# A change to a kernel

A Trainium2 kernel in raw Bass. Each change is traced through the code before it is run; then its result is given, and at the end why.

## The inputs

From the reference program:

~~~python
D_MODEL = 1024
BATCH = 1
SEQ = 256
DEPTH = 1
GRID_W = 64
NA_HEADS = 8
NA_HEAD_DIM = 64
NA_WIN_ROWS_MAX = 8
NA_WIN_COLS = 16
NA_WIDTH = NA_HEADS * NA_HEAD_DIM
MLA_HEADS = 8
MLA_Q_RANK = 256
MLA_KV_RANK = 128
MLA_NOPE_DIM = 64
MLA_ROPE_DIM = 32
MLA_V_DIM = 64
MLA_QK_DIM = MLA_NOPE_DIM + MLA_ROPE_DIM
MLA_WIDTH = MLA_HEADS * MLA_V_DIM
ROPE_THETA = 10000.0
ATTN_BLOCK = 128
IN_SPLITS = (NA_WIDTH, NA_WIDTH, NA_WIDTH, MLA_Q_RANK, MLA_KV_RANK, MLA_ROPE_DIM, D_MODEL, D_MODEL)
IN_COLS = 3 * NA_WIDTH + MLA_Q_RANK + MLA_KV_RANK + MLA_ROPE_DIM + 2 * D_MODEL
N_EXPERTS = 64
TOP_K = 8
N_GROUPS = 8
TOPK_GROUPS = 4
EXPERT_FF = 256
SHARED_FF = 256
ROUTED_SCALE = 2.5
MOE_CHUNK = 128
EPS = 1e-6
NEG_BIG = -1e30
DEPTH_2 = 2
CTX_LEN = 256
CHUNK = 128
A_HEADS = 4
A_HEAD_DIM = 128
A_W = A_HEADS * A_HEAD_DIM
B_GROUPS = 4
B_GROUP_DIM = 128
B_W = B_GROUPS * B_GROUP_DIM
AB_IN = 3 * A_W + 2 * B_W
AB_OUT = A_W + B_W
C_HEADS = 16
C_KV_HEADS = 4
C_HEAD_DIM = 64
def setup_inputs(seed=0):
    out = dict(first_inputs(seed))
    for name, value in second_inputs(seed + 1).items():
        if name != "x":
            out[name + "_2"] = value
    return out
def setup_inputs(seed=0):
    import zlib
    import numpy as np
    out = dict(_drawn_inputs(seed))
    spreads = {}
    factors = {'g_norm1': 8.0,
     'g_na_q': 8.0,
     'g_na_k': 8.0,
     'na_rpb': 8.0,
     'g_q_lat': 8.0,
     'w_uq': 3.748,
     'g_kv_lat': 8.0,
     'g_mla_q': 8.0,
     'g_mla_k': 8.0,
     'ctx_2': 4.189,
     'norm_g_2': 7.477,
     'ada_b_2': 3.0,
     'v_norm_g_2': 8.0,
     'spatial_b_2': 8.0,
     'sink_logit_2': 8.0,
     'final_g_2': 2.884}
    for name, (base, spread) in spreads.items():
        noise = np.random.default_rng([zlib.crc32(name.encode()), seed]).standard_normal(out[name].shape)
        drawn = base * np.exp(spread * noise) if base else spread * noise
        out[name] = __import__('jax').numpy.asarray(drawn.astype(out[name].dtype))
    for name, factor in factors.items():
        out[name] = (out[name] * factor).astype(out[name].dtype)
    return out
~~~

## The kernel

This version passes the check below. Parts that the changes do not touch are left out, as marked.

~~~python
from contextlib import ExitStack
import numpy as np
import concourse.bass as bass
from concourse import mybir
ALU = mybir.AluOpType
ACT = mybir.ActivationFunctionType
F32 = mybir.dt.float32
BF16 = mybir.dt.bfloat16
F32R = mybir.dt.float32r
I32 = mybir.dt.int32
U32 = mybir.dt.uint32
AXX = mybir.AxisListType.X
P = 128
D = 1024
KT = D // P
T = 256
TT = T // P
# ... lines 18 to 49 left out
    at, out = 0, []
# ... lines 51 to 85 left out
EPS = 1e-6
# ... lines 87 to 90 left out
HALVES = [(r + 16) % 32 for r in range(32)]
# ... lines 92 to 98 stand in the diff
                b2=48, vg=4, fg=8, ebias=64, sink=16)
def offsets(widths):
    at, out = 0, {}
# ... lines 102 to 105 left out
C_AT, C_W = offsets(C_WIDTHS)
# ... lines 107 to 113 stand in the diff
            return ctx.enter_context(nc.sbuf_tensor(name, shape, dt))
        sems = {}
        def S(name):
            if name not in sems:
                sems[name] = ctx.enter_context(nc.semaphore(name))
            return sems[name]
        ring = sb("ring", [P, RING, SLAB])
        xT = sb("resid", [P, 2, KT, T])
        hT = sb("hT", [P, KT, 2 * T])
# ... lines 123 to 127 left out
        quarters = sb("quarters", [P, 256])
# ... lines 129 to 131 left out
        ones = sb("ones", [P, P])
        rstd = sb("rstd", [P, 512])
        stat = sb("stat", [P, 512])
        with nc.sbuf_tensor("halves", [P, 2, 2, 1024], F32R) as halves:
            pass
        arena = sb("arena", [P, ARENA])
        def ar(at, n, *dims, parts=P, lo=0):
            v = arena[lo:lo + parts, at:at + n]
            if len(dims) == 2:
                v = v.rearrange("p (a b) -> p a b", a=dims[0])
            if len(dims) == 3:
                v = v.rearrange("p (a b c) -> p a b c", a=dims[0], b=dims[1])
            return v
        def cc(name, a=0, b=None):
            src, at = (cs, C_AT) if name in C_AT else (cs2, C2_AT)
            lo, hi = at[name]
            if src is cs2 and lo >= DFT_W:
                src, lo, hi = cs_late, lo - DFT_W, hi - DFT_W
            return src[:, lo + a:(hi if b is None else lo + b)]
        def vv(name, a=0, b=None):
            lo, hi = V_AT[name]
            return ve[:, lo + a:(hi if b is None else lo + b)]
        qk = ar(0, 2048, 8, 256)
        vna = ar(2048, 1024, 2, 512)
        lat = ar(3072, 1024, 4, 256)
        sgate = ar(4096, 4096, 16, 256)
        qm = ar(8192, 2048, 8, 256)
# ... lines 159 to 175 stand in the diff
        hid = conds[:, 256:512]
# ... lines 177 to 225 left out
        gmk = small[:, 656:672].rearrange("p (a b) -> p a b", a=2)
# ... lines 227 to 229 left out
        mask = small[:, 832:960].rearrange("p (a b) -> p a b", a=2)
        pos1 = small[:, 1224:1352].rearrange("p (a b) -> p a b", a=2)
        den = small[:, 1480:1484]
        mark = sb("mark", [1, 32])
# ... lines 234 to 240 stand in the diff
        zT = ar(0, 4096, 16, 256)
# ... lines 242 to 258 left out
        with nc.sbuf_tensor("bias_room", [P, 8 * RUN + 1024], F32) as bias_room:
            braw = bias_room[:, 0:8 * RUN].rearrange("p (a b) -> p a b", a=8)
            bmask = bias_room[:, 8 * RUN:8 * RUN + 1024].rearrange("p (a b) -> p a b", a=2)
        with nc.sbuf_tensor("yhalf", [P, 2, 1024], F32R) as yhalf:
# ... lines 263 to 276 left out
        def full(eng, name):
            b, n = place[name]
            eng.wait_ge(psum_full[b], n + 1)
        def done(eng, name):
            b, n = place[name]
            eng.wait_ge(psum_done[b], n + 1)
        def bk(name):
            return bank[place[name][0]]
        def emptied(ins, name):
            ins.then_inc(psum_done[place[name][0]], 1)
# ... lines 287 to 376 left out
        def ends(n, end):
            slab_end[n] = end
            let_go.append(n)
            if given:
                given[0].append(n)
# ... lines 382 to 420 left out
        def _(pe):
            mmul = nc.tensor.matmul
            def open_group(name, b):
                if uses[b]:
                    pe.wait_ge(psum_done[b], uses[b])
                place[name] = (b, uses[b])
                uses[b] += 1
                return bank[b]
            def close_group(ins, name):
                ins.then_inc(psum_full[place[name][0]], 1)
# ... lines 431 to 435 left out
            def take_slab(src):
                n = ask(src)
                return arrived(n), n
# ... lines 439 to 487 left out
            def eight(n):
                return ring[:, slot_of[n], :].rearrange("p (k c) -> p k c", k=8)
# ... lines 490 to 522 left out
            def pair_of_heads(kind):
                n_heads, head, nk = KINDS[kind]
# ... lines 525 to 531 stand in the diff
                            if nk == 256:
# ... lines 533 to 566 left out
            def early_attention():
                ops = dict(na=pair_of_heads("na"), mla=pair_of_heads("mla"))
                def scores(p):
                    kind, i = EARLY[p]
                    ops[kind][0](i)
                def values(p):
                    kind, i = EARLY[p]
                    ops[kind][2](i)
                scores(0)
                scores(1)
                for f in FIRST_FILL:
                    ada_slab(*f)
                for p, (kind, i) in enumerate(EARLY):
                    if p + 2 < len(EARLY):
                        scores(p + 2)
                    ops[kind][1](2 * i)
                    ops[kind][1](2 * i + 1)
                    for f in FILL[p]:
                        ada_slab(*f)
                    if p >= 1:
                        values(p - 1)
                values(7)
                ada_fold(2)
# ... lines 590 to 606 left out
            pe.wait_ge(S("constants_set"), 3)
            rms_sums("sum1", 0, 256, squared="sq1")
            pe.wait_ge(S("silu_c"), 1)
            in_at = {}
            def first_inputs(slab, t, ks):
                name = (f"qk{slab}", t)
                if slab not in in_at:
                    in_at[slab] = take_slab(("in", slab))[1]
# ... lines 615 to 629 stand in the diff
            ada_slab("ada1", 0)
# ... lines 631 to 656 left out
                leave_to_vector(i)
# ... lines 658 to 675 stand in the diff
                leave_to_vector(i)
# ... lines 677 to 695 left out
            rms_sums("sum_ql", 5, 256, tiles=2, src=lambda k: sqt[:, k, 0:256])
            pe.wait_ge(S("sq_kvl"), 1)
# ... lines 698 to 704 stand in the diff
            leave_to_vector(10)
# ... lines 706 to 728 stand in the diff
            ends(n, ("uv", 1))
            leave_to_vector(12)
# ... lines 731 to 786 stand in the diff
                wa, na = take_slab(("pna", half))
                wb, nb = take_slab(("pmla", half))
# ... lines 789 to 834 left out
                    mm = nc.tensor.transpose(o[:, P * k:P * k + P], rows[:, 4 * (g % 2) + k, (g // 2) * P:(g // 2) * P + P], cc("ident"))
# ... lines 836 to 872 left out
                    mm = nc.tensor.transpose(o[0:64, P * t:P * t + P], src[:, t, :], cc("ident"))
# ... lines 874 to 1086 left out
                    nc.tensor.transpose(o[:, P * f:P * f + P], hid[:, P * f:P * f + P], cc("ident"))
# ... lines 1088 to 1139 left out
                    nc.tensor.transpose(bank[6][:, P * f:P * f + P], hid[:, P * f:P * f + P], cc("ident"))
# ... lines 1141 to 1180 left out
                        mm = nc.tensor.transpose(o[:, at:at + P], acc[:, t, P * d:P * d + P], cc("ident"))
# ... lines 1182 to 1430 left out
        def _(pool):
            g = nc.gpsimd
            g.memset(silc[:], 0.0).then_inc(S("constants_set"), 1)
            g.memset(silc2[:], 0.0).then_inc(S("constants_set"), 1)
            g.memset(ones[:], 1.0).then_inc(S("constants_set"), 1)
            g.memset(last_ms[:, 2:3], EPS).then_inc(S("constants_set"), 1)
# ... lines 1437 to 1450 stand in the diff
                    r = braw[:, h, :]
# ... lines 1452 to 1456 left out
            def partial_sums(tag, side=0):
                lo, hi = T * side, T * side + T
                for k in range(1, KT - 1):
# ... lines 1460 to 1462 left out
                    g.tensor_tensor(hT[:, 0, lo:hi], hT[:, 0, lo:hi], hT[:, k, lo:hi], ALU.add).then_inc(S(tag + "_part"), 1)
            partial_sums("sq3c", side=1)
            pool.wait_ge(S("rstd_c"), 1)
            for k in range(KT):
                g.tensor_tensor(hT[:, k, T:2 * T], xT[:, 1, k, :], rstd[:, T:2 * T], ALU.mult).then_inc(S("h3c_scaled"), 1)
# ... lines 1468 to 1498 left out
                g.tensor_scalar(gdiag[:, k, :], cc("ident"), vv("fg", k, k + 1), None, ALU.mult).then_inc(S("gain_diag"), 1)
            partial_sums("sq5")
        @block.scalar
        def _(act):
            a = nc.scalar
            steps = [0]
            def link(ins):
                steps[0] += 1
                ins.then_inc(S("act_step"), 1)
                act.wait_ge(S("act_step"), steps[0])
# ... lines 1509 to 1523 left out
            def root(n, src, tag, cols, parts=P):
                which = "late" if tag in LATE else tag
                act.wait_ge(S(which + "_ms"), LATE.get(tag, n))
                a.activation(src[0:parts, 0:cols], src[0:parts, 0:cols], ACT.Sqrt).then_inc(S(which + "_rt"), 1)
            root(1, rstd, "n1", 256)
            def square(tag, k, side=0):
                a.activation(hT[:, k, T * side:T * side + T], xT[:, side, k, :], ACT.Square).then_inc(S(tag), 1)
            def shift(tag, k, by, side=0):
                act.wait_ge(S(tag + "_scaled"), k + 1)
                v = hT[:, k, T * side:T * side + T]
                a.activation(v, v, ACT.Identity, bias=by).then_inc(S(tag), 1)
            def load_table(f):
                a.activation(mark2[0:1, 0:1], ones[0:1, 0:1], f)
            for i in range(4):
# ... lines 1538 to 1544 stand in the diff
                    shift("h1", k, mod1[:, k:k + 1])
# ... lines 1546 to 1548 left out
            for s in range(4):
                for t in range(2):
# ... lines 1551 to 1572 stand in the diff
            a.activation(sqt[:, 0, 256:512], bk("kvl")[:, 0:256], ACT.Square).then_inc(S("sq_kvl"), 1)
            emptied(a.copy(lat[:, 2, :], bk("kvl")[:, 0:256]), "kvl")
# ... lines 1575 to 1623 stand in the diff
                for h in (2 * i, 2 * i + 1):
# ... lines 1625 to 1629 left out
                    for t in range(TT):
                        o = probs(kind, h)[:, nk * t:nk * t + nk]
                        src = bk((kind, "s", h))[:, 256 * t:256 * t + 256] if kind == "mla" else o
                        ins = a.activation(o, src, ACT.Exp, bias=att[:, h % 4, 2 + t:3 + t],
                                           scale=rq[:, 2 * h + t:2 * h + t + 1] if kind == "mla" else 1.0,
# ... lines 1635 to 1637 left out
                    else:
                        ins.then_inc(S(kind + "_exp"), 1)
            def turned(kind, i):
                for h in (2 * i, 2 * i + 1):
                    for j in range(KINDS[kind][2] // 256):
                        full(act, (kind, "t", h, j))
                        emptied(a.copy(turned_at(kind, h)[:, 512 * j:512 * j + 512], bk((kind, "t", h, j))[:, :]), (kind, "t", h, j))
            exponents(*EARLY[0])
            exponents(*EARLY[1])
            for p in range(8):
# ... lines 1648 to 1651 left out
                    ada_quarters(2)
# ... lines 1653 to 1659 stand in the diff
            root(1, rstd[:, T:2 * T], "n3c", T)
# ... lines 1661 to 1666 left out
            def first_part(g):
                full(act, ("tk", g))
                a.activation(halves[:, 0, g // 2, 512 * (g % 2):512 * (g % 2) + 512], bk(("tk", g))[:, :], ACT.Copy,
                             scale=row_rms[:, g // 2:g // 2 + 1]).then_inc(S("part_a"), 1)
            done(act, "rt")
            a.activation(small[:, 0:128], small[:, 0:128], ACT.Sigmoid).then_inc(S("scores"), 1)
# ... lines 1673 to 1846 left out
        def _(dve):
# ... lines 1848 to 1850 left out
            def link(ins):
                steps[0] += 1
                ins.then_inc(S("dve_step"), 1)
                dve.wait_ge(S("dve_step"), steps[0])
            def signal(name):
                signals[0] += 1
                v.tensor_copy(mark[0:1, signals[0]:signals[0] + 1], mark[0:1, 0:1]).then_inc(S(name), 1)
            def bc(ap, *dims):
                return bass.AP(ap.tensor, ap.offset, [list(ap.ap[0])] + [list(d) for d in dims])
# ... lines 1860 to 1867 left out
                    link(v.scalar_tensor_tensor(out=gs[:, i:i + 2, 0], in0=mod1[:, 8 + i:10 + i], scalar=1.0, in1=vv("g1", i, i + 2),
                                                op0=ALU.add, op1=ALU.mult))
# ... lines 1870 to 1887 left out
            def scale(tag, k, side=0):
# ... lines 1889 to 1897 left out
            for i in range(4):
                ada(("first", i))
# ... lines 1900 to 1908 stand in the diff
# ... lines 1909 to 1918 left out
            v.tensor_scalar(co, an, LIM, -LIM, ALU.min, ALU.max).then_inc(S("angle"), 1)
            def weigh_slab(i):
                n = side_slabs[i]
                dve.wait_ge(slab_in[slot_of[n]], 16 * loads[n])
                for t in range(2):
                    j = 2 * SIDE[i] + t
                    if i:
                        dve.wait_ge(S("ada_side"), 2 * i + t - 1)
                    v.tensor_tensor_reduce(out=products[:, 2 * t:2 * t + 2, :].rearrange("p a (b c) -> p a b c", b=2),
                                           in0=ring[:, slot_of[n], 1024 * t:1024 * t + 1024].rearrange("p (a b c) -> p a b c", a=2, b=2),
                                           in1=c_row.rearrange("p (a b) c -> p a b c", a=2), scale=1.0,
# ... lines 1930 to 1940 stand in the diff
            emptied(v.tensor_scalar(stat[:, 0:256], bk("sum_ql")[:, 0:256], 1.0 / 256, EPS, ALU.mult, ALU.add), "sum_ql")
            full(dve, "sum_kvl")
# ... lines 1943 to 1949 stand in the diff
# ... lines 1950 to 1954 left out
# ... lines 1955 to 1960 stand in the diff
                mx = att[:, h % 4, :]
# ... lines 1962 to 1966 left out
# ... lines 1967 to 2032 stand in the diff
# ... lines 2033 to 2041 left out
                v.tensor_scalar(att[:, h % 4, 2:4], att[:, h % 4, 0:2], -1.0, None, ALU.mult).then_inc(S("na_negmax"), 1)
# ... lines 2043 to 2049 stand in the diff
                    (na_scores if kind == "na" else mla_scores)(h)
# ... lines 2051 to 2126 left out
                last = v.tensor_tensor(cmpb[:, t], cmpb[:, t], cc("gtri").rearrange("p (a b) -> p a b", a=8), ALU.mult)
# ... lines 2128 to 2141 left out
            v.tensor_tensor(mask, rep, sel, ALU.not_equal).then_inc(S("mask"), 1)
# ... lines 2143 to 2153 left out
            v.tensor_scalar(perm, cc("iota", 0, 64)[0:64, :], rank_col, None, ALU.is_equal).then_inc(S("perm_made"), 1)
# ... lines 2155 to 2163 left out
                        last = v.tensor_tensor(to[:, :, at:at + n_slots], bc(cc("iota"), [0, 2], [1, n_slots]),
                                               bc(src, [src.ap[1][0], 2], [0, n_slots]), ALU.is_equal)
# ... lines 2166 to 2169 left out
                    last = v.tensor_tensor(to.rearrange("p t (g w) -> p t g w", g=G), bc(cc("iota"), [0, 2], [0, G], [1, W]),
                                           bc(src, [src.ap[1][0], 2], [1, G], [0, W]), ALU.is_equal)
# ... lines 2172 to 2200 left out
            v.tensor_copy(identb, cc("ident")).then_inc(S("ident_made"), 1)
            def gate_part(q):
                return g3[:, :, 0:3 * E].rearrange("p t (e q) -> p t e q", q=3)[:, :, :, q]
# ... lines 2204 to 2354 left out
                        v.tensor_scalar(chosen[0][:, t, SLOTS * u:SLOTS * u + SLOTS], cc("iota", 0, SLOTS), posx[:, t, bass.ds(code, 1)], None, ALU.is_equal)
                        v.tensor_scalar(picked[:, t, SLOTS * u:SLOTS * u + SLOTS], cc("iota", 0, SLOTS), posx[:, t, bass.ds(code, 1)], None, ALU.is_equal)
# ... lines 2357 to 2572 left out
            for t in range(TT):
                full(dve, ("rows", t, 0))
                v.tensor_scalar(outs[:, t, 0:512], bk(("rows", t, 0))[:, :], last_ms[:, t:t + 1], None, ALU.mult).then_inc(S("left_out"), 1)
# ... lines 2576 to 2581 left out
def shape_constants():
    c, c2 = np.zeros((P, C_W), np.float64), np.zeros((P, C2_W), np.float64)
    def put(name, a):
        to, (lo, hi) = (c, C_AT[name]) if name in C_AT else (c2, C2_AT[name])
        a = np.asarray(a, np.float64)
        to[:a.shape[0], lo:hi] = a.reshape(a.shape[0], -1)
    i = np.arange(P)
# ... lines 2589 to 2595 stand in the diff
    put("dft_c", np.concatenate([np.cos(ang), -np.sin(ang)], 1))
# ... lines 2597 to 2602 left out
    inv = 10000.0 ** (-np.arange(16) / 16)
# ... lines 2604 to 2610 left out
    put("wmask", np.concatenate([np.where(np.abs(q - k) <= 128, 0.0, NEG), np.zeros((P, 2, T))], 2))
# ... lines 2612 to 2618 stand in the diff
    cap = np.zeros(E)
# ... lines 2620 to 2628 left out
def kernel(**inputs):
# ... lines 2630 to 2646 left out
    vecs = np.concatenate([vec[k] for k in V_WIDTHS], 1)
    by_feature = lambda a: a.reshape(T, 8, P).transpose(2, 1, 0)
# ... lines 2649 to 2659 left out
    by_head = lambda w: w.reshape(1024, 16, 64)[:, order].reshape(1024, 1024)
# ... lines 2661 to 2665 left out
    part = dict(ada1=np.concatenate([slab8(ada[:, :2048]), by_output(ada[:, 2048:])]), ada2=np.concatenate([slab8(x["ada_w_2"][0]), slab8(x["ada_w_2"][1])]),
                uq=np.pad(x["w_uq"][0].reshape(2, P, 768).transpose(1, 0, 2).reshape(1, P, 1536), ((0, 0), (0, 0), (0, 512))),
# ... lines 2668 to 2676 left out
    experts = np.concatenate([gu, dn], 1)
# ... lines 2678 to 2684 stand in the diff
    arrays = {k: np.ascontiguousarray(v) for k, v in arrays.items()}
# ... lines 2686 to 2691 left out
~~~

## The check

Each version is built for the chip and then run in the instruction-level simulator with its race detector on. The run must end, and the outputs must be finite and agree with the reference within bounds. A version can fail by a data race, a semaphore race, a deadlock, NaN or inf, wrong values, a read of memory that it has not written, or a refusal by the build. The simulator fills memory that was never written with NaN and refuses most reads of bytes that still belong to an earlier tile. The race detector takes semaphore waits and drains, with what follows from them, as order. Queue order serves between TensorE's matmuls and transposes, except in the row-tile case below; on another engine it does not order a compute instruction's write after an earlier compute instruction's read, whatever the distance. It also counts as data races, when nothing orders them, two engines on one PSUM bank and 32-partition quadrant, reads included; two matmuls from different row tiles of one tiling mode into one bank and quadrant; and two Pool instructions in which different Q7 cores both read or both write the same 16 partitions, the cores being counted from each operand's start partition. A wait on an engine's compute instruction covers its earlier compute instructions. Most reads of SBUF or PSUM bytes last written under another tensor's name are refused, padding included.

## Change 1, to the kernel above

~~~diff
--- before.py
+++ after.py
@@ -92,7 +92,7 @@
 FAST = [("ab", s) for s in (1, 2, 3, 4, 5, 8, 9, 6, 7)] + [("cin", s) for s in (0, 2, 3, 6, 7, 8, 9, 4, 5, 1)]
 STAGE_OF = [("h3", 0)] * 9 + [("h4", 1)] * 10
 OPENS = (0, 9)
-C_WIDTHS = dict(fold=32, bones=P, fold64=64, ident=P, tri=P, iota=P, namask=64, invf=1, gtri=64,
+C_WIDTHS = dict(fold=32, fold64=64, ident=P, tri=P, iota=P, namask=64, invf=16, gtri=64,
                 codes=NONE, caps=NONE, by_row=E, by_col=1, expert=1)
 C2_WIDTHS = dict(dft_c=256, dft_l=2 * 256, cos2=256, sin2=256, wmask=2 * 512)
 V_WIDTHS = dict(c=8, c2=16, b_ada=48, g1=8, gq=1, gk=1, gql=2, gkv=1, gmq=1, gmk=1, g2=8, ng2=16,
@@ -107,7 +107,7 @@
 C2_AT, C2_W = offsets(C2_WIDTHS)
 DFT_W = C2_AT["cos2"][0]
 V_AT, V_W = offsets(V_WIDTHS)
-V_EARLY, C_EARLY = V_AT["g1"][1], C_AT["bones"][1]
+V_EARLY, C_EARLY = V_AT["g1"][1], C_AT["fold"][1]
 def build(nc, x_d, ctx_d, consts_d, consts2_d, vecs_d, pos_d, rpb_d, spat_d, router_d, crow_d, slabs_d, exp_d, out_d):
     with ExitStack() as ctx:
         def sb(name, shape, dt=F32):
@@ -159,17 +159,24 @@
         km = ar(10240, 2048, 8, 256)
         vm = ar(12288, 1024, 2, 512)
         yT = qk
-        angles = ar(3072, 5 * 256, 5, 256)
+        angles = ar(3072, 5 * 32, 5, 32)
         products = hT[:, 4:8, T:2 * T].bitcast(BF16)
         c_row = hT[:, 0:4, T:2 * T]
         merged = qm
         sqt = ar(13312, 1024, 2, 512)
-        rope_c = ar(14336, 256)
-        rope_s = ar(14592, 256)
+        ktok = ar(13312, 1536, 2, 8, 96)
         pr = sb("pr", [P, 2, 1024])
         pT = sb("pT", [P, 2, 1024])
         att = sb("att", [P, 4, 8])
         small = pT[:, :, :].rearrange("p a b -> p (a b)")
+        qtok = small[:, 0:1536].rearrange("p (t c) -> p t c", t=2)
+        squared = [small[:, 1536:2048], stat[:, :]]
+        rope_s = quarters[:, 0:32].rearrange("p (t c) -> p t c", t=2)
+        rope_c = quarters[:, 32:64].rearrange("p (t c) -> p t c", t=2)
+        krot = quarters[:, 64:128].rearrange("p (t c) -> p t c", t=2)
+        krot_s = quarters[:, 128:192].rearrange("p (t c) -> p t c", t=2)
+        krot_2 = quarters[:, 192:256].rearrange("p (t c) -> p t c", t=2)
+        heads = sb("heads", [P, 34])
         xg3 = ar(4096, 3 * 1024, 3, 4, 256)
         chosen = [rstd[:, 128 * n:128 * n + 128].bitcast(BF16).rearrange("p (t s) -> p t s", t=2) for n in range(2)]
         sgt = conds[:, 0:256]
@@ -234,7 +241,7 @@
         gqs = att[:, 3, 6:7]
         mark2 = sb("mark2", [1, 1])
         last_ms = sb("last_ms", [P, 3])
-        rq = sb("rq", [P, 33])
+        rq = sb("rq", [P, 49])
         rtS = small2[:, 1600:1857]
         row_rms = sb("row_rms", [P, TT])
         shifted = sb("shifted", [P, 2 * TT])
@@ -525,7 +532,8 @@
                 per = nk // 256
                 def scores(i):
                     if kind == "mla":
-                        pe.wait_ge(S("m_ready"), i + 1)
+                        done(pe, ("qt", i))
+                        done(pe, ("kt", i))
                     for t in range(TT):
                         for h in (2 * i, 2 * i + 1):
                             hd = head(h)
@@ -615,15 +623,16 @@
                 o = open_group(name, 2 * slab + t) if ks[0] == 0 else bk(name)
                 for k in ks:
                     h_tile("h1", k)
-                    mm = mmul(o[:, 0:256], eight(in_at[slab])[:, k, t * P:(t + 1) * P], hT[:, k, 0:256], start=(k == 0), stop=(k == KT - 1))
+                    mm = mmul(o[:, 0:256], hT[:, k, t * P:(t + 1) * P], eight(in_at[slab])[:, k, :], start=(k == 0), stop=(k == KT - 1))
                 if ks[-1] == KT - 1:
                     close_group(mm, name)
                     if t == 1:
                         ends(in_at[slab], name)
-            def head_squares(j):
-                pe.wait_ge(S("sq_qk"), j + 1)
-                o = open_group(("qkn", j), 6 + j % 2)
-                close_group(mmul(o[:, 0:256], cc("bones"), sqt[:, j % 2, 0:256], start=True, stop=True), ("qkn", j))
+            def turned_heads(name, b, parts, tiles):
+                o = open_group(name, b)
+                for n, tile in enumerate(tiles):
+                    mm = nc.tensor.transpose(o[0:parts, P * n:P * n + P], tile, cc("ident"))
+                close_group(mm, name)
             def two_ks(slab, i):
                 for t in range(2):
                     first_inputs(slab, t, (2 * i, 2 * i + 1))
@@ -658,18 +667,14 @@
             for t in range(2):
                 o = open_group(("qk3", t), t)
                 for k in range(KT):
-                    mm = mmul(o[:, 0:256], w[:, k, t * P:(t + 1) * P], hT[:, k, 0:256], start=(k == 0), stop=(k == KT - 1))
+                    mm = mmul(o[:, 0:256], hT[:, k, t * P:(t + 1) * P], w[:, k, :], start=(k == 0), stop=(k == KT - 1))
                 close_group(mm, ("qk3", t))
-                head_squares(2 * t)
-                head_squares(2 * t + 1)
             ends(n, ("qk3", 1))
             _, n = take_slab(("in", 4))
             for i in (2, 3):
                 leave_to_vector(i)
             for t in range(2):
                 tok_tile(("vna0", t), n, t, 2 + t)
-                head_squares(4 + 2 * t)
-                head_squares(5 + 2 * t)
             ends(n, ("vna0", 1))
             tok_tiles("vna1", ("in", 5), 2, [1, 2])
             for i in (4, 5):
@@ -698,7 +703,9 @@
             rms_sums("sum_kvl", 6, 256, tiles=1, src=lambda k: sqt[:, k, 256:512])
             done(pe, "krot4")
             o = open_group("krot", 4)
-            close_group(mmul(o[64:96, 0:256], cc("fold"), lat[:, 3, :], start=True, stop=True), "krot")
+            for t in range(TT):
+                mm = mmul(o[:, 32 * t:32 * t + 32], lat[:, 3, t * P:(t + 1) * P], cc("fold"), start=True, stop=True)
+            close_group(mm, "krot")
             def gate_tiles(s):
                 t_tiles(f"gt{s}", ("in", 8 + s), 2, [1, 2], 256)
             gate_tiles(0)
@@ -706,23 +713,21 @@
             pe.wait_ge(S("qln"), 2)
             w, n = take_slab(("uq", 0))
             w = w[:, 0:1536].rearrange("p (k c) -> p k c", k=2)
-            for g in range(4):
-                o = open_group(("uq", g), 1 + g % 2)
-                for h in range(2):
+            for t in range(TT):
+                for half in range(2):
+                    g = 2 * t + half
+                    o = open_group(("uq", g), (1, 2, 3, 5)[g])
                     for k in range(2):
-                        mm = mmul(o[0:96, 256 * h:256 * h + 256], w[:, k, 96 * (2 * g + h):96 * (2 * g + h) + 96],
-                                  lat[:, k, :], start=(k == 0), stop=(k == 1))
-                close_group(mm, ("uq", g))
+                        mm = mmul(o[:, 0:384], lat[:, k, t * P:(t + 1) * P], w[:, k, 384 * half:384 * half + 384],
+                                  start=(k == 0), stop=(k == 1))
+                    close_group(mm, ("uq", g))
             ends(n, ("uq", 3))
             leave_to_vector(11)
             pe.wait_ge(S("kvn"), 1)
             w, n = take_slab(("ukv", 0))
-            for g in range(4):
-                o = open_group(("uk", g), 1 + g % 2)
-                for h in range(2):
-                    mm = mmul(o[0:64, 256 * h:256 * h + 256], w[:, 64 * (2 * g + h):64 * (2 * g + h) + 64],
-                              lat[:, 2, :], start=True, stop=True)
-                close_group(mm, ("uk", g))
+            for t in range(TT):
+                o = open_group(("uk", t), 6 + t)
+                close_group(mmul(o[:, :], lat[:, 2, t * P:(t + 1) * P], w[:, 0:512], start=True, stop=True), ("uk", t))
             for t in range(2):
                 o = open_group(("uv", t), 1 + t % 2)
                 close_group(mmul(o[:, :], lat[:, 2, t * P:(t + 1) * P], w[:, 512:1024], start=True, stop=True), ("uv", t))
@@ -731,56 +736,24 @@
             gate_tiles(1)
             gate_tiles(2)
             leave_to_vector(13)
+            pe.wait_ge(S("qk_scaled"), TT)
+            for i in range(4):
+                turned_heads(("qkt", i), 3 + i, P, [pr[:, t, P * j:P * j + P] for j in (2 * i, 2 * i + 1) for t in range(TT)])
             gate_tiles(3)
             leave_to_vector(14)
+            pe.wait_ge(S("q_turned"), TT)
+            for i in range(4):
+                turned_heads(("qt", i), 3 + i, 96, [qtok[:, t, 96 * h:96 * h + 96] for h in (2 * i, 2 * i + 1) for t in range(TT)])
             gate_tiles(4)
             leave_to_vector(15)
-            def key_sums(g):
-                pe.wait_ge(S("sq_m"), g + 1)
-                o = open_group(("msum", 4 + g), 4 + g % 2)
-                close_group(mmul(o[0:96, :], ones[0:96, 0:96], sqt[0:96, g % 2, :], start=True, stop=True), ("msum", 4 + g))
-            def query_sums(g):
-                pe.wait_ge(S("sq_m"), 5 + g)
-                o = open_group("mq_sums", 3) if g == 0 else bk("mq_sums")
-                for h in range(2):
-                    for t in range(TT):
-                        c = 4 * g + 2 * h + t
-                        mm = mmul(o[:, c:c + 1], sqt[0:96, g % 2, 256 * h + P * t:256 * h + P * t + P], ones[0:96, 0:1],
-                                  start=True, stop=True)
-                if g < 3:
-                    mm.then_inc(S("mq_read"), 1)
-                else:
-                    close_group(mm, "mq_sums")
-            def gate_part(s, t, b, ks):
-                n = gate_slab[s]
-                o = open_group((f"gt{s}", t), b) if ks[0] == 0 else bk((f"gt{s}", t))
-                for k in ks:
-                    mm = mmul(o[:, 0:256], eight(n)[:, k, t * P:(t + 1) * P], hT[:, k, 0:256], start=(k == 0), stop=(k == KT - 1))
-                if ks[-1] == KT - 1:
-                    close_group(mm, (f"gt{s}", t))
-            gate_slab = {}
-            key_sums(0)
-            key_sums(1)
-            gate_slab[5] = take_slab(("in", 13))[1]
-            gate_part(5, 0, 1, range(0, 4))
-            key_sums(2)
-            key_sums(3)
-            gate_part(5, 0, 1, range(4, KT))
-            gate_part(5, 1, 2, range(0, 4))
-            query_sums(0)
-            gate_part(5, 1, 2, range(4, KT))
-            ends(gate_slab[5], ("gt5", 1))
-            query_sums(1)
-            gate_slab[6] = take_slab(("in", 14))[1]
-            gate_part(6, 0, 0, range(0, 4))
-            query_sums(2)
-            gate_part(6, 0, 0, range(4, KT))
-            gate_part(6, 1, 7, range(0, 4))
-            query_sums(3)
-            gate_part(6, 1, 7, range(4, KT))
-            ends(gate_slab[6], ("gt6", 1))
-            gate_tiles(7)
-            pe.wait_ge(S("qk_ready"), 8)
+            pe.wait_ge(S("k_scaled"), TT)
+            for i in range(4):
+                turned_heads(("kt", i), (0, 7, 3, 4)[i], 96, [ktok[:, t, h, :] for h in (2 * i, 2 * i + 1) for t in range(TT)])
+            for s in (5, 6, 7):
+                gate_tiles(s)
+            for i in range(4):
+                done(pe, ("qkt", i))
+            early_attention()
             early_attention()
             done(pe, ("na", "o", 3))
             for half in range(2):
@@ -1437,14 +1410,6 @@
             pool.wait_ge(S("const_in"), 48)
             pool.wait_ge(S("bias_in"), 32)
             for h in range(8):
-                if h == 2:
-                    pool.wait_ge(S("rope_tab"), 1)
-                    for gg in range(4):
-                        pool.wait_ge(S("q_turned"), gg + 1)
-                        for hh in range(2):
-                            v = qm[0:96, 2 * gg + hh, :]
-                            last = g.tensor_tensor(v, v, rope_c[0:96, :], ALU.mult)
-                        last.then_inc(S("q_cos"), 1)
                 if h >= 2:
                     done(pool, ("na", "s", h - 2))
                 for t in range(TT):
@@ -1538,7 +1503,7 @@
                 ada_quarters(("first", i))
                 if i == 3:
                     act.dma_start(cs[:, C_EARLY:C_W], consts_d[:, C_EARLY:C_W]).then_inc(S("const_in"), 16)
-                    act.dma_start(stat[0:96, 0:256].bitcast(I32), pos_d).then_inc(S("const_in"), 16)
+                    act.dma_start(rq[:, 0:2].bitcast(I32), pos_d).then_inc(S("const_in"), 16)
                     act.dma_start(ve[:, V_EARLY:V_W], vecs_d[:, V_EARLY:V_W]).then_inc(S("const_in"), 16)
                     act.dma_start(c_row, crow_d.rearrange("p (a b) -> p a b", a=4)).then_inc(S("vec_in"), 16)
                 for k in (2 * i, 2 * i + 1):
@@ -1551,22 +1516,22 @@
                     j = 2 * s + t
                     full(act, (f"qk{s}", t))
                     if j >= 2:
-                        full(act, ("qkn", j - 2))
+                        act.wait_ge(S("heads_summed"), j - 1)
                     a.activation(sqt[:, j % 2, 0:256], bk((f"qk{s}", t))[:, 0:256], ACT.Square).then_inc(S("sq_qk"), 1)
-                    emptied(a.copy(qk[:, j, :], bk((f"qk{s}", t))[:, 0:256]), (f"qk{s}", t))
+                    emptied(a.copy(pr[:, t, 256 * s:256 * s + 256], bk((f"qk{s}", t))[:, 0:256]), (f"qk{s}", t))
                 if s == 0:
                     act.wait_ge(S("vec_in"), 32)
                     a.activation(c_row, c_row, ACT.Silu).then_inc(S("silu_c"), 1)
             act.wait_ge(S("angle"), 1)
-            a.activation(rope_s[0:96, :], angles[0:96, 3, :], ACT.Sin)
-            a.activation(rope_c[0:96, :], angles[0:96, 4, :], ACT.Sin).then_inc(S("rope_tab"), 1)
+            a.activation(quarters[:, 0:32], angles[:, 3, :], ACT.Sin)
+            a.activation(quarters[:, 32:64], angles[:, 4, :], ACT.Sin).then_inc(S("rope_tab"), 1)
             for s in range(2):
                 for t in range(2):
                     full(act, (f"vna{s}", t))
                     emptied(a.copy(vna[:, t, 256 * s:256 * s + 256], bk((f"vna{s}", t))[:, 0:256]), (f"vna{s}", t))
             for t in range(2):
                 full(act, ("ql", t))
-                full(act, ("qkn", 6 + t))
+                act.wait_ge(S("heads_summed"), 7 + t)
                 a.activation(sqt[:, t, 0:256], bk(("ql", t))[:, 0:256], ACT.Square).then_inc(S("sq_ql"), 1)
                 emptied(a.copy(lat[:, t, :], bk(("ql", t))[:, 0:256]), ("ql", t))
             full(act, "kvl")
@@ -1575,49 +1540,53 @@
             full(act, "krot4")
             emptied(a.copy(lat[:, 3, :], bk("krot4")[:, 0:256]), "krot4")
             full(act, "krot")
-            emptied(a.copy(lat[64:96, 3, :], bk("krot")[64:96, 0:256]), "krot")
+            emptied(a.copy(quarters[:, 64:128], bk("krot")[:, 0:64]), "krot")
             root(1, stat, "lt", 512)
-            root(2, pr[:, :, :].rearrange("p a b -> p (a b)"), "lt", 2048)
+            act.wait_ge(S("heads_ms"), 1)
+            a.activation(heads[:, 0:32], heads[:, 0:32], ACT.Sqrt).then_inc(S("heads_rt"), 1)
             act.dma_start(xT[:, 1, :, :], ctx_d).then_inc(S("ctx_in"), 16)
             def gate_tiles(s):
                 for t in range(2):
                     full(act, (f"gt{s}", t))
                     emptied(a.activation(sgate[:, 2 * s + t, :], bk((f"gt{s}", t))[:, 0:256], ACT.Sigmoid), (f"gt{s}", t))
             gate_tiles(0)
-            for gg in range(4):
-                full(act, ("uq", gg))
-                emptied(a.copy(qm[0:96, 2 * gg:2 * gg + 2, :].rearrange("p a b -> p (a b)"), bk(("uq", gg))[0:96, :]), ("uq", gg))
-            for gg in range(4):
-                full(act, ("uk", gg))
-                emptied(a.copy(km[0:64, 2 * gg:2 * gg + 2, :].rearrange("p a b -> p (a b)"), bk(("uk", gg))[0:64, :]), ("uk", gg))
+            for g in range(4):
+                t, half = g // 2, g % 2
+                full(act, ("uq", g))
+                if g == 1:
+                    act.wait_ge(S("kvn"), 1)
+                if g >= 2:
+                    act.wait_ge(S("latent_summed"), g - 1)
+                a.activation(squared[half][:, 0:384], bk(("uq", g))[:, 0:384], ACT.Square).then_inc(S("sq_m"), 1)
+                emptied(a.copy(qtok[:, t, 384 * half:384 * half + 384], bk(("uq", g))[:, 0:384]), ("uq", g))
+            for t in range(2):
+                full(act, ("uk", t))
+                act.wait_ge(S("latent_summed"), 3 + t)
+                a.activation(squared[t], bk(("uk", t))[:, :], ACT.Square).then_inc(S("sq_m"), 1)
+                emptied(a.copy(ktok[:, t, :, 0:64], bk(("uk", t))[:, :].rearrange("p (h c) -> p h c", h=8)), ("uk", t))
             for t in range(2):
                 full(act, ("uv", t))
                 emptied(a.copy(vm[:, t, :], bk(("uv", t))[:, :]), ("uv", t))
-            for s in (1, 2, 3):
+            gate_tiles(1)
+            act.wait_ge(S("constants_set"), 4)
+            act.wait_ge(S("latent_ms"), 1)
+            a.activation(rq[:, 0:32], rq[:, 0:32], ACT.Sqrt, bias=last_ms[:, 2:3], scale=1.0 / 96).then_inc(S("mk_rt"), 1)
+            gate_tiles(2)
+            for i in range(4):
+                full(act, ("qkt", i))
+                emptied(a.activation(qk[:, 2 * i:2 * i + 2, :].rearrange("p a b -> p (a b)"), bk(("qkt", i))[:, :], ACT.Copy,
+                                     scale=gqs if i < 2 else vv("gk")), ("qkt", i))
+            gate_tiles(3)
+            for i in range(4):
+                full(act, ("qt", i))
+                emptied(a.copy(qm[0:96, 2 * i:2 * i + 2, :].rearrange("p a b -> p (a b)"), bk(("qt", i))[0:96, :]), ("qt", i))
+            gate_tiles(4)
+            for i in range(4):
+                full(act, ("kt", i))
+                emptied(a.activation(km[0:96, 2 * i:2 * i + 2, :].rearrange("p a b -> p (a b)"), bk(("kt", i))[0:96, :], ACT.Copy,
+                                     scale=rq[0:96, 48:49]), ("kt", i))
+            for s in (5, 6):
                 gate_tiles(s)
-            def squares_of(src, gg):
-                v = src[0:96, 2 * gg:2 * gg + 2, :].rearrange("p a b -> p (a b)")
-                a.activation(sqt[0:96, gg % 2, :], v, ACT.Square).then_inc(S("sq_m"), 1)
-            for gg in (0, 1):
-                act.wait_ge(S("m_in"), 4 + gg + 1)
-                squares_of(km, gg)
-            gate_tiles(4)
-            for gg in (2, 3):
-                act.wait_ge(S("m_in"), 4 + gg + 1)
-                full(act, ("msum", 2 + gg))
-                squares_of(km, gg)
-            for gg in (0, 1):
-                full(act, ("msum", 6 + gg))
-                squares_of(qm, gg)
-            root(1, pT[:, :, :].rearrange("p a b -> p (a b)"), "mk", 2048, 96)
-            gate_tiles(5)
-            for gg in (2, 3):
-                act.wait_ge(S("mq_read"), gg - 1)
-                squares_of(qm, gg)
-            gate_tiles(6)
-            full(act, "mq_sums")
-            act.wait_ge(S("constants_set"), 4)
-            emptied(a.activation(rq[:, 0:16], bk("mq_sums")[:, 0:16], ACT.Sqrt, bias=last_ms[:, 2:3], scale=1.0 / 96), "mq_sums")
             gate_tiles(7)
             def exponents(kind, i):
                 nk = KINDS[kind][2]
@@ -1653,7 +1622,6 @@
                 if p == 6:
                     act.dma_start(wr, router_d).then_inc(S("router_in"), 16)
             act.wait_ge(S("ctx_in"), 16)
-            act.wait_ge(S("m_ready"), 4)
             act.wait_ge(S("ada_side"), 2 * len(SIDE))
             for k in range(KT):
                 square("sq3c", k, side=1)
@@ -1900,9 +1868,11 @@
                 scale("h1", 2 * i)
                 scale("h1", 2 * i + 1)
             dve.wait_ge(S("const_in"), 48)
-            pf, an, tn, sn, co = (angles[0:96, n, :] for n in range(5))
-            link(v.tensor_copy(pf, stat[0:96, 0:256].bitcast(I32)))
-            link(v.tensor_scalar(an, pf, cc("invf")[0:96, :], None, ALU.mult))
+            pf, an, tn, sn, co = (angles[:, n, :] for n in range(5))
+            link(v.tensor_copy(pf[:, 0:TT], rq[:, 0:2].bitcast(I32)))
+            for t in range(TT):
+                ins = v.tensor_scalar(an[:, 16 * t:16 * t + 16], cc("invf"), pf[:, t:t + 1], None, ALU.mult)
+            link(ins)
             MAGIC = 12582912.0
             link(v.tensor_scalar(tn, an, 1.0 / TWO_PI, MAGIC, ALU.mult, ALU.add))
             link(v.tensor_scalar(tn, tn, -MAGIC, None, ALU.add))
@@ -1930,11 +1900,13 @@
                                                   scalar=vv("b_ada", j, j + 1), op0=ALU.mult, op1=ALU.add, accum_out=mod1[:, j:j + 1]).then_inc(S("ada_side"), 1)
             dve.wait_ge(S("silu_c"), 2)
             for j in range(8):
-                full(dve, ("qkn", j))
-                emptied(v.tensor_scalar(pr[:, j // 4, 256 * (j % 4):256 * (j % 4) + 256], bk(("qkn", j))[:, 0:256],
-                                        1.0 / 64, EPS, ALU.mult, ALU.add), ("qkn", j))
+                dve.wait_ge(S("sq_qk"), j + 1)
+                at = 16 * (j % 2) + 4 * (j // 2)
+                v.tensor_reduce(heads[:, at:at + 4], sqt[:, j % 2, 0:256].rearrange("p (h c) -> p h c", h=4), AXX, ALU.add).then_inc(S("heads_summed"), 1)
                 for i in ((), (0, 1), (), (2,), (), (3,), (), (4, 5))[j]:
                     weigh_slab(i)
+            dve.wait_ge(S("heads_summed"), 8)
+            v.tensor_scalar(heads[:, 0:32], heads[:, 0:32], 1.0 / 64, EPS, ALU.mult, ALU.add).then_inc(S("heads_ms"), 1)
             for i in (6, 7):
                 weigh_slab(i)
             full(dve, "sum_ql")
@@ -1943,7 +1915,6 @@
             emptied(v.tensor_scalar(stat[:, 256:512], bk("sum_kvl")[:, 0:256], 1.0 / 128, EPS, ALU.mult, ALU.add), "sum_kvl")
             done(dve, "sum_kvl")
             done(dve, "sum_ql")
-            signal("lt_ms")
             signal("lt_ms")
             dve.wait_ge(S("lt_rt"), 1)
             link(v.reciprocal(stat[:, :], stat[:, :]))
@@ -1955,6 +1926,14 @@
             v.scalar_tensor_tensor(out=lat[:, 2, :], in0=lat[:, 2, :], scalar=vv("gkv"), in1=stat[:, 256:512],
                                    op0=ALU.mult, op1=ALU.mult).then_inc(S("kvn"), 1)
             link(v.tensor_scalar(gqs, vv("gq"), 0.125, None, ALU.mult))
+            dve.wait_ge(S("heads_rt"), 1)
+            link(v.reciprocal(heads[:, 0:32], heads[:, 0:32]))
+            for s in range(4):
+                for t in range(TT):
+                    done(dve, (f"qk{s}", t))
+            for t in range(TT):
+                by_head = pr[:, t, :].rearrange("p (h c) -> p h c", h=16)
+                v.tensor_tensor(by_head, by_head, bc(heads[:, 16 * t:16 * t + 16], [1, 16], [0, 64]), ALU.mult).then_inc(S("qk_scaled"), 1)
             for i in (8, 9):
                 weigh_slab(i)
             def normalise(kind, h, nk):
@@ -1967,66 +1946,51 @@
             def pair_out(kind, i, dst):
                 full(dve, (kind, "o", i))
                 emptied(v.tensor_copy(dst, bk((kind, "o", i))[:, 0:256]), (kind, "o", i))
-            dve.wait_ge(S("lt_rt"), 2)
-            prf = pr[:, :, :].rearrange("p a b -> p (a b)")
-            link(v.reciprocal(prf, prf))
-            for j in range(8):
-                done(dve, (f"qk{j // 2}", j % 2))
-                g = gqs if j < 4 else vv("gk")
-                v.scalar_tensor_tensor(out=qk[:, j, :], in0=qk[:, j, :], scalar=g, in1=prf[:, 256 * j:256 * j + 256],
-                                       op0=ALU.mult, op1=ALU.mult).then_inc(S("qk_ready"), 1)
-            def turned(gg):
-                return pT[64:96, gg // 2, 512 * (gg % 2):512 * (gg % 2) + 512]
+            def latent_sums(g, to, src):
+                dve.wait_ge(S("sq_m"), g + 1)
+                v.tensor_reduce(to, src, AXX, ALU.add).then_inc(S("latent_summed"), 1)
+            def halves_of(x):
+                return x.rearrange("p n (a c) -> p n a c", a=2)
+            q_sums = rq[:, 0:16].rearrange("p (h t) -> p h t", t=2)
+            k_sums = rq[:, 16:32].rearrange("p (h t) -> p h t", t=2)
+            for g in range(4):
+                t, half = g // 2, g % 2
+                latent_sums(g, q_sums[:, 4 * half:4 * half + 4, t], squared[half][:, 0:384].rearrange("p (h c) -> p h c", h=4))
+            done(dve, "krot")
             dve.wait_ge(S("rope_tab"), 1)
-            for gg in range(4):
-                done(dve, ("uq", gg))
-                q = qm[64:96, 2 * gg:2 * gg + 2, :].rearrange("p a b -> p (a b)")
-                v.stream_shuffle(out=turned(gg), in_=q, mask=HALVES).then_inc(S("q_turned"), 1)
-            done(dve, "krot")
-            t2 = sqt[64:96, 0, 0:256]
-            link(v.stream_shuffle(out=t2, in_=lat[64:96, 3, :], mask=HALVES))
-            link(v.tensor_tensor(t2, t2, rope_s[64:96, :], ALU.mult))
-            link(v.tensor_tensor(lat[64:96, 3, :], lat[64:96, 3, :], rope_c[64:96, :], ALU.mult))
-            link(v.tensor_tensor(lat[64:96, 3, :], lat[64:96, 3, :], t2, ALU.add))
-            for gg in range(4):
-                dve.wait_ge(S("q_turned"), gg + 1)
-                t2 = turned(gg).rearrange("p (a b) -> p a b", a=2)
-                link(v.tensor_tensor(t2, t2, bc(rope_s[64:96, :], [0, 2], [1, 256]), ALU.mult))
-                dve.wait_ge(S("q_cos"), gg + 1)
-                q = qm[64:96, 2 * gg:2 * gg + 2, :].rearrange("p a b -> p (a b)")
-                v.tensor_tensor(q, q, turned(gg), ALU.add).then_inc(S("m_in"), 1)
-            for gg in range(4):
-                done(dve, ("uk", gg))
-                for h in range(2):
-                    last = v.tensor_copy(km[64:96, 2 * gg + h, :], lat[64:96, 3, :])
-                last.then_inc(S("m_in"), 1)
-            def mean_of(gg):
-                return pT[0:96, gg // 2, 512 * (gg % 2):512 * (gg % 2) + 512].rearrange("p (a b) -> p a b", a=2)
-            for i in (10, 11):
-                weigh_slab(i)
-            for gg in range(4):
-                if gg == 2:
-                    weigh_slab(12)
-                full(dve, ("msum", 4 + gg))
-                emptied(v.tensor_scalar(mean_of(gg), bk(("msum", 4 + gg))[0:96, :].rearrange("p (a b) -> p a b", a=2),
-                                        1.0 / 96, EPS, ALU.mult, ALU.add), ("msum", 4 + gg))
-            done(dve, ("msum", 7))
-            done(dve, ("msum", 6))
-            signal("mk_ms")
-            link(v.tensor_tensor(rq[0:96, 32:33], vv("gmq")[0:96, :], vv("gmk")[0:96, :], ALU.mult))
-            weigh_slab(13)
+            link(v.tensor_tensor(halves_of(krot_s), halves_of(krot), bc(rope_s, [16, 2], [0, 2], [1, 16]), ALU.mult))
+            link(v.tensor_tensor(halves_of(krot), halves_of(krot), bc(rope_c, [16, 2], [0, 2], [1, 16]), ALU.mult))
+            v.tensor_tensor(krot[:, :, 0:16], krot[:, :, 0:16], krot_s[:, :, 16:32], ALU.subtract)
+            link(v.tensor_tensor(krot[:, :, 16:32], krot[:, :, 16:32], krot_s[:, :, 0:16], ALU.add))
+            link(v.tensor_tensor(krot_2, krot, krot, ALU.mult))
+            link(v.tensor_reduce(heads[:, 32:34], krot_2, AXX, ALU.add))
+            for t in range(TT):
+                latent_sums(4 + t, k_sums[:, :, t], squared[t].rearrange("p (h c) -> p h c", h=8))
+            dve.wait_ge(S("latent_summed"), 6)
+            v.tensor_tensor(k_sums, k_sums, bc(heads[:, 32:34], [0, 8], [1, 2]), ALU.add).then_inc(S("latent_ms"), 1)
+            link(v.tensor_tensor(rq[0:96, 48:49], vv("gmq")[0:96, :], vv("gmk")[0:96, :], ALU.mult))
+            weigh_slab(10)
+            for g in range(4):
+                done(dve, ("uq", g))
+            for t in range(TT):
+                x = qtok[:, t, :].rearrange("p (h c) -> p h c", h=8)[:, :, 64:96]
+                xs = lat[:, t, :].rearrange("p (h c) -> p h c", h=8)
+                link(v.tensor_tensor(halves_of(xs), halves_of(x), bc(rope_s[:, t, :], [0, 8], [0, 2], [1, 16]), ALU.mult))
+                link(v.tensor_tensor(halves_of(x), halves_of(x), bc(rope_c[:, t, :], [0, 8], [0, 2], [1, 16]), ALU.mult))
+                v.tensor_tensor(x[:, :, 0:16], x[:, :, 0:16], xs[:, :, 16:32], ALU.subtract)
+                v.tensor_tensor(x[:, :, 16:32], x[:, :, 16:32], xs[:, :, 0:16], ALU.add).then_inc(S("q_turned"), 1)
+            weigh_slab(11)
             dve.wait_ge(S("mk_rt"), 1)
-            for gg in range(4):
-                r = mean_of(gg)
-                link(v.reciprocal(r, r))
-                o = km[0:96, 2 * gg:2 * gg + 2, :]
-                v.scalar_tensor_tensor(out=o, in0=o, scalar=rq[0:96, 32:33], in1=r,
-                                       op0=ALU.mult, op1=ALU.mult).then_inc(S("m_ready"), 1)
-            done(dve, "mq_sums")
-            link(v.reciprocal(rq[:, 0:16], rq[:, 0:16]))
+            link(v.reciprocal(rq[:, 0:32], rq[:, 0:32]))
             link(v.tensor_scalar(rq[:, 0:16], rq[:, 0:16], 96 ** -0.5, None, ALU.mult))
-            link(v.tensor_scalar(rq[:, 16:32], rq[:, 0:16], -1.0, None, ALU.mult))
-            for i in (14, 15):
+            link(v.tensor_scalar(rq[:, 32:48], rq[:, 0:16], -1.0, None, ALU.mult))
+            for t in range(2):
+                done(dve, ("uk", t))
+            for t in range(TT):
+                r = rq[:, 16 + t:17 + t]
+                v.tensor_tensor(ktok[:, t, :, 0:64], ktok[:, t, :, 0:64], bc(r, [2, 8], [0, 64]), ALU.mult)
+                v.tensor_tensor(ktok[:, t, :, 64:96], bc(krot[:, t, :], [0, 8], [1, 32]), bc(r, [2, 8], [0, 32]), ALU.mult).then_inc(S("k_scaled"), 1)
+            for i in (12, 13, 14, 15):
                 weigh_slab(i)
             def na_scores(h):
                 if h >= 4:
@@ -2043,7 +2007,7 @@
             def mla_scores(h):
                 full(dve, ("mla", "s", h))
                 link(v.tensor_reduce(att[:, h % 4, 0:2], bk(("mla", "s", h))[:, :].rearrange("p (a b) -> p a b", a=2), AXX, ALU.max))
-                v.tensor_tensor(att[:, h % 4, 2:4], att[:, h % 4, 0:2], rq[:, 16 + 2 * h:18 + 2 * h], ALU.mult).then_inc(S("mla_negmax"), 1)
+                v.tensor_tensor(att[:, h % 4, 2:4], att[:, h % 4, 0:2], rq[:, 32 + 2 * h:34 + 2 * h], ALU.mult).then_inc(S("mla_negmax"), 1)
             def maxima(p):
                 kind, i = EARLY[p]
                 for h in (2 * i, 2 * i + 1):
@@ -2589,7 +2553,6 @@
     put("ident", np.eye(P))
     put("fold", (i[:, None] % 32) == np.arange(32)[None, :])
     put("fold64", (i[:, None] % 64) == np.arange(64)[None, :])
-    put("bones", (i[:, None] // 64) == (i[None, :] // 64))
     put("tri", i[:, None] < i[None, :])
     put("iota", np.tile(np.arange(P), (P, 1)))
     ang = TWO_PI * np.outer(i, i) / P
@@ -2612,7 +2575,7 @@
     cq, ck = (i % 64)[:, None], np.arange(64)[None, :]
     st = np.clip(cq - 8, 0, 48)
     put("namask", np.where((ck >= st) & (ck < st + 16), 0.0, NEG))
-    put("invf", np.concatenate([np.zeros(64), -inv, inv])[:, None])
+    put("invf", np.broadcast_to(inv[None, :], (P, 16)))
     g = np.arange(8)
     put("gtri", np.broadcast_to((g[None, :] < g[:, None]).reshape(1, 64), (P, 64)))
     put("codes", np.broadcast_to((NONE - np.arange(NONE))[None, :], (P, NONE)))
@@ -2678,7 +2641,7 @@
     consts, consts2 = shape_constants()
     consts2 = np.concatenate([consts2, rows(x["spatial_b_2"][0])], 1)
     arrays = dict(
-        x=by_feature(x["x"][0]), ctx=by_feature(x["ctx_2"][0]), consts=consts, consts2=consts2, vecs=vecs, positions=np.broadcast_to(x["positions"], (96, T)),
+        x=by_feature(x["x"][0]), ctx=by_feature(x["ctx_2"][0]), consts=consts, consts2=consts2, vecs=vecs, positions=x["positions"].reshape(TT, P).T,
         rpb=x["na_rpb"][0][:, :, ::-1],
         spatial=x["spatial_w_2"][0].transpose(2, 0, 1), router=x["w_router"][0].reshape(8, P, E).transpose(1, 0, 2),
         c_row=rows(x["c"][0]), stream=stream, experts=experts)
~~~

### Trace

1. Hunks in order.
- `C_WIDTHS`: drops `bones`, `invf` grows to 16. `C_EARLY` now ends at `fold`.
- Views: `angles` 5x32, `ktok` at arena 13312, `qtok`/`squared` in `small` and `stat`, rope tables and `krot*` in `quarters`, new `heads` [P,34], `rq` 49 wide.
- PE: `scores` waits on `("qt", i)` and `("kt", i)`. q/k inputs become token-major. `head_squares` becomes `turned_heads`. `krot`, `uq`, `uk` are token-major. The `msum`/`mq_sums` groups go, `qkt`/`qt`/`kt` transposes come, and the call before the `("na", "o", 3)` wait changes.
- Pool: the `q_cos` work is removed.
- ACT: positions go into `rq[:, 0:2]`, copies into `pr`, squares for `sq_m`, roots on `heads` and `rq`, evacuations of `qkt`/`qt`/`kt`.
- DVE: head sums by `tensor_reduce`, rope on tokens, scaling of `pr` and `ktok`.
- Host: `bones` gone, `invf` broadcast, positions transposed to [128, 2].

2. Space: `ktok` ends at 13312 + 1536 = 14848, and the removed `rope_s` ended at 14592 + 256 = 14848, so the arena still covers it. `heads` and `rq` add 34 + 16 floats, 200 bytes, while the constants shrink by 128 - 15 = 113 floats. Growth is negligible.

3. Constants: does PE use `ident` before it arrives? Its first printed use here is in `turned_heads`, after `pe.wait_ge(S("qk_scaled"), TT)`. DVE reaches that increment only after `dve.wait_ge(S("const_in"), 48)`, so the late part is in.

4. q/k path. For slab s, tile t, `hT[:, k, t*P:(t+1)*P]` is stationary [128,128] and `eight(...)[:, k, :]` is moving, 256 columns. Output is tokens by 256 features, four heads of 64. ACT squares into `sqt[:, j % 2]`. At j = 2 it waits `heads_summed` 1, at j = 7 it waits 6. The later `ql` square for t = 0 waits 7 and for t = 1 waits 8, so each slot has been reduced before rewriting. `at = 16*(j%2)+4*(j//2)`: j = 0 gives 0, j = 3 gives 20, j = 7 gives 28, matching `heads[:, 16*t:...]` for t = j % 2.

5. Is `pr` complete when scaled? DVE runs `done(dve, (f"qk{s}", t))` for all eight groups after `heads_rt`. It multiplies in place, incrementing `qk_scaled` twice. PE waits for 2. Transposes i = 0..3 go to banks 3..6, four 128-column blocks each, 2 KiB, exactly one bank. Order (head pair, t) gives 2 x 256 columns, matching `qk[:, 2*i:2*i+2, :]`. i < 2 covers q's 512 features and takes `gqs`, whose write is linked before `qk_scaled`.

6. Rope: `angles` (arena 3072..3231) lies inside `lat[:, 0]`. Who orders the Sin reads before `lat` is overwritten? Both are on ACT, where queue order is not enough. ACT's `ql` copy waits for the `ql` matmul group. The banks of that group stand in lines left out, so the full chain cannot be shown; the Sin reads precede the `vna` copies that release banks 1 and 2 or 2 and 3. `rope_tab` guards the DVE reads. Rotation: x1 cos - x2 sin in the low half, x2 cos + x1 sin in the high half, consistent with positive `inv`. Both read `xs` or `krot_s` after a `link`; the halves written are disjoint.

7. Latent sums: `squared[1]` is `stat`. ACT at g = 1 waits `kvn`, produced by the last listed DVE read of `stat`. g = 2 waits `latent_summed` 1 and g = 3 waits 2; `uk` t waits 3 + t. DVE issues the q reductions before krot work and the `uk` reductions after it, so the counts are reachable. The k sums get `heads[:, 32:34]` added after `latent_summed` reaches 6, which includes the q sums, then `latent_ms` releases the root.

8. `ktok` covers old `sqt` and beyond. Its first write follows `latent_summed` 3, long after DVE took `sum_ql`/`sum_kvl`, so PE reads of `sqt` are finished. The columns 64:96 come from DVE with `k_scaled`, so all 96 are written before PE transposes. `kt` banks 0, 7, 3, 4 are reopened through `open_group`, which waits for `psum_done`.

9. Removed waits: `qk_ready` 8 is replaced by `done(pe, ("qkt", i))`; PE's `m_ready` by `qt` and `kt` done. `q_cos`, `mq_read`, `m_in` lose both producer and waiter. These match.

10. The attention call. The old text after `pe.wait_ge(S("qk_ready"), 8)` had one `early_attention()`, an unchanged context line. The new text adds another directly above it:
`+            early_attention()`
`             early_attention()`.
Is the call therefore made twice? The plus line and the context line both stand in the version after, so yes.

11. Does a second run matter? `open_group` does `place[name] = (b, uses[b])` and then `uses[b] += 1`. The first call places `("na", "s", 0)`, or whichever head `EARLY[0]` names, at (b, u). The second places the same name at (b', u') with a later use of its bank. `place` is a plain dictionary and the later entry replaces the earlier one.

12. The consumers are built after the PE block: ACT, DVE and Pool call `full(eng, name)`, which waits `psum_full[b] >= n + 1` with the last placement. They also go through the eight pairs only once (`for p in range(8)`). So DVE's `maxima(0)` waits for the score group of the second call.

13. Can PE get to that second group? In the first call it issues `scores(0)`, `scores(1)`, then within the loop `ops[kind][1](2 * i)`, the turning of probabilities, which need ACT's exponentials. ACT needs `na_negmax` or `mla_negmax`, which DVE increments only after its `full` on the scores. DVE stands on a count that the first call's group does not reach, if banks match, since a second use of a bank lies behind the first in PE order. The lines with the turn's wait are left out, but even without it, reopening any score bank demands `psum_done[b]` from the first call's group, which nobody empties twice: `emptied` is issued once per name.

14. Count for that: two groups per name by PE, one `emptied` per name by the consumers. `pe.wait_ge(psum_done[b], uses[b])` counts both groups, so every bank used by early attention falls short. The cycle PE -> consumer -> PE holds on every schedule. The second call also repeats `ada_slab` and `ada_fold(2)`; whether the hidden `ask` would reject a repeated slab while building is not printed.

15. Ranking: the doubled call is certain and stops the machine at the first early scores. No printed line before it shows a race, an unwritten read or an illegal operand. The open point of step 6 is only possible. A refusal from hidden slab bookkeeping is a lesser possibility. The forecast is that the engines wait on each other for ever.

Verdict before the run: it deadlocks (chance of passing: 3 in 100).

### Result

The version deadlocked.

~~~text
DeadlockException: Deadlock detected!
simulate(): machine quiescent with 46 timeline(s) still parked — deadlock:
  core 0 I-6019: parked on SemWait { wait: SyncWait { sync_type: semaphore, id: 130, ant_name: Some("ada_read"), wait_mode: sem_ge_imm, wait_value: Some(9), wait_reg: None }, receive_overhead_ns: 0 }
  core 0 I-660: parked on SemWait { wait: SyncWait { sync_type: semaphore, id: 108, ant_name: Some("psum_done0"), wait_mode: sem_ge_imm, wait_value: Some(5), wait_reg: None }, receive_overhead_ns: 29 }
  core 0 I-8070: parked on SemWait { wait: SyncWait { sync_type: semaphore, id: 108, ant_name: Some("psum_done0"), wait_mode: sem_ge_imm, wait_value: Some(9), wait_reg: None }, receive_overhead_ns: 35 }
[cut]
~~~

## Trying a fix

Steps 10 to 14 found it: early_attention() stands twice. The message parks I-660 on psum_done0 at 5, I-8070 on psum_done0 at 9 and I-6019 on ada_read at 9; the 9 on psum_done0 is likely a count that the repeated groups raised. The rest is cut.

~~~diff
--- before.py
+++ after.py
@@ -754,5 +754,4 @@
             for i in range(4):
                 done(pe, ("qkt", i))
-            early_attention()
             early_attention()
             done(pe, ("na", "o", 3))
~~~

With one call, each early name is placed once and has one emptied per group, so the bank counts of PE and its consumers agree again. The four waits on qkt stay ahead of it. No space is added. The remaining risk is a fault hidden behind the deadlock: the reuse of quarters, stat and pT by the token-major path, or left-out slab bookkeeping. The printed waits there look sufficient, so a pass is likely. Chance of passing: 88 in 100.

The patched version passed the check.

The pass confirms that the added call was the fault and that no second one stood behind it in this check; the patched version was not run on a chip. The patch cures the fault, gives up no part of the change but the repeated call, and adds no wait. What raised the 9 on psum_done0 was a guess at left-out lines, marked likely in the try; the message does not say which engines stood on the three counts.

## Why change 1 failed

The rule comes from the code: `open_group` records a new use of a bank for a name, a consumer waits for the last recorded one, and reopening the bank needs every earlier use emptied. So every group whose bank is opened again needs a consumer that empties it first, built with that group's own placement. Here the consumers are built after the whole PE block and once per name, so a name opened twice leaves them only the second placement. Before the change one call gave one group per name. The Trainium skill's page "Debugging Trainium Hangs" lists unsatisfiable semaphore waits as a cause of hangs, so a chip would hang too (not run).

The trace in hindsight. The forecast was right. Step 10 decided it by reading the plus line together with the context line; steps 11 to 14 gave the mechanism. Step 13 leaned on left-out lines for the turn's wait and on banks matching; step 12 includes Pool among callers of `full`, though the printed Pool lines show only `done`. Where exactly PE stops, in step 15 "at the first early scores", is also a guess. The result settles that the build accepted the repeated slabs of step 14. The possible race of step 6 stands in the patched version with the same lines, and that version passed the race detector; this says nothing about the chip.

To carry over. When a diff adds a call right above an identical context line, count the calls in the resulting text, and if the callee opens named groups, compare the openings per name with the emptyings per name on the consumers.
